# A change to a kernel

A Trainium2 kernel in Tile. Each change is traced through the code before it is run; then its result is given, and at the end why.

## The inputs

From the reference program:

~~~python
D_MODEL = 2048
BATCH = 1
SEQ = 256
DEPTH = 1
MIX_WIDTH = D_MODEL
ATTN_WIDTH = MIX_WIDTH // 2
CONV_WIDTH = MIX_WIDTH - ATTN_WIDTH
HEAD_DIM = 128
N_HEADS = ATTN_WIDTH // HEAD_DIM
CONV_GROUP = 128
N_CONV_GROUPS = CONV_WIDTH // CONV_GROUP
CONV_K = 3
IN_WIDTH = 3 * ATTN_WIDTH + 3 * CONV_WIDTH
MOBA_BLOCK = 256
MOBA_TOPK = 3
Q_CHUNK = 32
D_FF = 5632
FFN_CONV_K = 3
EPS = 1e-6
NEG_INF = -1e30
kernel_name = "hybrid_moba_shortconv_convffn_block"
_drawn_inputs = setup_inputs
def setup_inputs(seed: int = 0) -> dict:
    key = jax.random.key(seed)
    ks = jax.random.split(key, 20)
    f32 = jnp.float32
    nrm = lambda k, shape, s: jax.random.normal(k, shape, f32) * s
    gain = lambda k, shape: 1.0 + 0.02 * jax.random.normal(k, shape, f32)
    return {
        "x": jax.random.normal(ks[0], (BATCH, SEQ, D_MODEL), f32),
        "c": jax.random.normal(ks[1], (BATCH, D_MODEL), f32),
        "w_ada": nrm(ks[2], (DEPTH, D_MODEL, 6 * D_MODEL), 0.5 * D_MODEL ** -0.5),
        "b_ada": nrm(ks[3], (DEPTH, 6 * D_MODEL), 0.02),
        "norm1_g": gain(ks[4], (DEPTH, D_MODEL)),
        "w_in": nrm(ks[5], (DEPTH, D_MODEL, IN_WIDTH), D_MODEL ** -0.5),
        "q_norm_g": gain(ks[6], (DEPTH, HEAD_DIM)),
        "k_norm_g": gain(ks[7], (DEPTH, HEAD_DIM)),
        "conv_w": nrm(ks[8], (DEPTH, CONV_K, CONV_WIDTH), CONV_K ** -0.5),
        "conv_b": nrm(ks[9], (DEPTH, CONV_WIDTH), 0.02),
        "attn_out_g": gain(ks[10], (DEPTH, ATTN_WIDTH)),
        "conv_out_g": gain(ks[11], (DEPTH, CONV_WIDTH)),
        "w_out": nrm(ks[12], (DEPTH, MIX_WIDTH, D_MODEL), MIX_WIDTH ** -0.5),
        "norm2_g": gain(ks[13], (DEPTH, D_MODEL)),
        "w_ffn_up": nrm(ks[14], (DEPTH, D_MODEL, 2 * D_FF), D_MODEL ** -0.5),
        "ffn_conv_w": nrm(ks[15], (DEPTH, FFN_CONV_K, 2 * D_FF), FFN_CONV_K ** -0.5),
        "ffn_conv_b": nrm(ks[16], (DEPTH, 2 * D_FF), 0.02),
        "w_ffn_down": nrm(ks[17], (DEPTH, D_FF, D_MODEL), D_FF ** -0.5),
    }
def setup_inputs(seed=0):
    import zlib
    import numpy as np
    out = dict(_drawn_inputs(seed))
    spreads = {}
    factors = {'norm1_g': 7.366,
     'q_norm_g': 8.0,
     'k_norm_g': 8.0,
     'conv_b': 8.0,
     'attn_out_g': 8.0,
     'conv_out_g': 8.0,
     'norm2_g': 8.0,
     'ffn_conv_b': 8.0}
    for name, (base, spread) in spreads.items():
        noise = np.random.default_rng([zlib.crc32(name.encode()), seed]).standard_normal(out[name].shape)
        drawn = base * np.exp(spread * noise) if base else spread * noise
        out[name] = __import__('jax').numpy.asarray(drawn.astype(out[name].dtype))
    for name, factor in factors.items():
        out[name] = (out[name] * factor).astype(out[name].dtype)
    return out
~~~

## The kernel

This version passes the check below. Parts that the changes do not touch are left out, as marked.

~~~python
from contextlib import ExitStack
import concourse.bass as bass
import concourse.tile as tile
from concourse import mybir
from concourse.masks import make_identity
from concourse._compat import with_exitstack
F32 = mybir.dt.float32
F32R = mybir.dt.float32r
AF = mybir.ActivationFunctionType
ALU = mybir.AluOpType
AX = mybir.AxisListType
P = 128
D = 2048
S = 256
NK = D // P
ATT = 1024
HD = 128
NH = 8
DFF = 5632
EPS = 1e-6
SCALE = HD ** -0.5
NEG = -1e30
SH1, SC1, G1, SH2, SC2, G2 = range(6)
CFG = {'plan': [['a', 0, 6], ['b', 0, 6], ['u', 6, 7], ['d', [[1, 's'], [0, 's'], [3, 's'], [2, 'AB'], [4, 's']]],
          ['u', 7, 11], ['d', [[6, 's'], [5, 'AB'], [8, 's'], [7, 'AB'], [9, 'AB']]], ['u', 11, 17],
          ['d', [[11, 's'], [10, 'AB'], [13, 's'], [12, 'AB'], [15, 's'], [14, 'AB']]], ['u', 17, 22]],
 'last': 16,
 'gate_rows': [30, 32, 34, 36, 38, 40, 46, 48, 50, 52, 54, 56, 58, 60, 62, 64],
 'unit_act': [0, 1, 2, 3, 4, 5, 6, 7],
 'join': [[-17, -14], [-10, -6]],
 'ada': [[2, 0, 2048, False, 26, 22], [5, 0, 2048, False, 40, 32],
         [0, 8, 512, True, 11, 12], [3, 8, 512, False, 55, 7], [4, 0, 1024, False, 23, 22], [0, 4, 512, True, 4, 6],
         [0, 12, 512, False, 17, 4], [1, 4, 512, False, 4, 6], [4, 12, 512, False, 67, 8], [1, 8, 1024, False, 9, 8],
         [4, 8, 512, False, 64, 8], [3, 0, 1024, False, 46, 10]],
 'bufs': [38, 6, 6, 3, 5],
 'early': [[0, 8], [0, 4], [1, 8], [1, 4]],
 'early_ada': [[1, 0, 128, True], [0, 0, 128, True], [1, 1, 128, True], [0, 1, 128, True], [1, 2, 256, True],
               [0, 2, 256, True]],
 'early_loads': [('a0.0', 0, 8), ('a0.0', 8, 16), ('a1.0', 0, 8), ('a1.0', 8, 16), ('w0', 0, 1), ('w0', 1, 2),
 ('w0', 2, 4), ('w1', 0, 2), ('a2.0', 0, 8), ('a2.0', 8, 16), ('a3.0', 0, 8), ('a3.0', 8, 16),
 ('w1', 2, 4), ('w2', 0, 4), ('w3', 0, 4), ('a4.0', 0, 8), ('a4.1', 0, 8), ('w4', 0, 4),
 ('a5.0', 0, 8), ('a5.1', 0, 8), ('w5', 0, 4)],
 'early_seq': ['raw 1', 'ada 0 0 0 8', 'ada 0 0 8 16', 'adev 0', 'cols 0', 'raw 2 3', 'x0', 'ada 1 0 0 8', 'rT',
 'x1', 'hf 0', 'tr 6 7', 'norm 4', 'hv 0 0 1', 'ada 1 0 8 16', 'adev 1', 'cols 1', 'hh 0', 'hl 0',
 'hi 0 1 2', 'lo 0 0 1', 'mm c0 0 01', 'mm c1 0 01', 'lo 0 1 2', 'mm c0 0 2', 'mm c1 0 2', 'norm 5',
 'hi 0 2 4', 'lo 0 2 4', 'mm x0 0', 'norm 6 7', 'hi 1 0 2', 'lo 1 0 2', 'ev c0', 'mm x1 0', 'ev c1',
 'mm v0 0', 'ada 2 0 0 16', 'adev 2', 'cols 2', 'hf 1', 'ev x0', 'ada 3 0 0 8', 'mm v1 0',
 'ada 3 0 8 16', 'adev 3', 'cols 3', 'hh 1', 'hl 1', 'hi 2 0 4', 'lo 2 0 4', 'mm x1 1', 'hi 3 0 4',
 'lo 3 0 4', 'ev x1', 'mm v0 1', 'mm v1 1', 'ev v0', 'norm 1 2 3', 'mm c0 1', 'hi 1 2 4',
 'lo 1 2 4', 'ev v1', 'mm c1 1', 'ev c0', 'ada 4 0 0 8', 'mm x0 1', 'ev c1', 'ada 4 1 0 8',
 'adev 4', 'cols 4', 'split 4', 'ev x0', 'mm g0 0', 'mm g0 1', 'ada 5 0 0 8', 'mm g1 0',
 'ada 5 1 0 8', 'adev 5', 'cols 5', 'ch 2 3', 'ev g0', 'mm g1 1', 'split 5', 'ev g1'],
 'turns': [['q', 0, 2], ['q', 2, 4], ['c', 2, 4], ['k', 0, 4],
           ['g', 2, 4], ['x', 2, 4], ['x', 4, 8], ['v', 2, 4], ['g1', 4, 8], ['k1', 4, 8], ['v0', 4, 8], ['c', 4, 8],
           ['g0', 4, 8], ['v1', 4, 8], ['q1', 4, 8], ['q0', 4, 16], ['k0', 4, 8], ['k0', 8, 16], ['v0', 8, 16],
           ['q1', 8, 12], ['q1', 12, 16], ['k1', 8, 16], ['v1', 8, 16], ['c0', 8, 16], ['x0', 8, 16], ['g0', 8, 16],
           ['x1', 8, 16], ['c1', 8, 16], ['g1', 8, 16]],
 'fill': [[3, 12]],
 'fill_at': [0, 14, 11],
 'tr3': 0,
 'keep': {},
 'taps': [1, 0, 0],
 'sslag': 1,
 'split': 8,
 'heads': [2, 8, 8, 4, 5, 5, 4, 4],
 'head_steps': [1, 1, 2, 3, 5],
 'conv': [[1, 3, 3, 3, 5, 8, 8, 8], [1, 2, 3, 2, 2, 3, 5, 5]],
 'qk': [[3, 5], [3, 7]],
 'norms': [52, 55],
 'x1': 47,
 'fcols': 14,
 'vload': 17,
 'slag': [[1, 3], [4, 9]],
 'hold': [1, 1, 0],
 'evac': [1, 1, 1],
 'sq': [5, 8, 2],
 'tr': [4, 7, 3],
 'part': 2,
 'up': [0, 1, 3],
 'gate': [-10, -9, -2, -1],
 'cls': {'add': 2,
         'h2_rest': 1,
         'att_n': 1,
         'qk_norm': 0,
         'out_norm': 0,
         'cols': -1,
         'conv_q': 0,
         'att_q': -1,
         'up_gate': 2,
         'hold_a': 2,
         'spread': 1,
# ... lines 92 to 145 left out
):
    nc = tc.nc
    mm = nc.tensor.matmul
    act = nc.scalar.activation
    V = nc.vector
    const = ctx.enter_context(tc.tile_pool(name="const", bufs=1))
    sb = ctx.enter_context(tc.tile_pool(name="sb", bufs=1))
    ps = ctx.enter_context(tc.tile_pool(name="ps", bufs=1, space=bass.MemoryType.PSUM))
    ctx.enter_context(tc.manual_schedule())
    def bank(name):
        return ps.tile([P, 512], F32, tag="b", bufs=8, name=name)
    N_T2K, N_T1K, N_RAW, N_HL, N_T4K = CFG["bufs"]
    def t2k(name, dt=F32):
        return sb.tile([P, 512], dt, tag="t2k", bufs=N_T2K, name=name)
    def t1k(name, dt=F32):
        return sb.tile([P, 256], dt, tag="t1k", bufs=N_T1K, name=name)
    def small(n, name):
        return sb.tile([P, n], F32, tag="small", bufs=16, name=name, padded_shape=[P, 32])
    def t4k(name, dt=F32):
        return sb.tile([P, 1024], dt, tag="t4k", bufs=N_T4K, name=name)
    def rows(t, srcs, queue):
        at = 0
        for src, r in srcs:
            queue.dma_start(t[at:at + r, :], src)
            at += r
    def by_p(v):
        return v.rearrange("(r p) -> r p", p=P)
# ... lines 173 to 176 left out
    ident = const.tile([P, P], F32, name="ident")
    make_identity(nc, ident)
    ones = const.tile([P, P], F32, name="ones")
    nc.vector.memset(ones, 1.0)
    onesr = const.tile([P, P], F32R, name="onesr")
    V.tensor_copy(onesr, ones)
    mask = const.tile([P, P], F32, name="mask")
# ... lines 184 to 186 left out
    maskb, identb = (const.tile([P, P], mybir.dt.bfloat16, name=n) for n in ("maskb", "identb"))
# ... lines 188 to 190 left out
    def to_cols(v, n, name):
        p = bank("pv_" + name)
        nc.tensor.transpose(p[:, :n], v[:n, :], ident[:n, :n])
        t = const.tile([P, n], F32, name=name)
        act(t, p[:, :n], AF.Copy)
        return t
    def rsqrt_a(ss, n, scale):
        m, t = small(n, "rsm"), small(n, "rst")
        V.tensor_scalar(m, ss, scale, EPS, op0=ALU.mult, op1=ALU.add)
        act(t, m, AF.Sqrt)
        return m, t
    def rsqrt_b(r, m, t):
        V.reciprocal(out=r, in_=t)
        V.scalar_tensor_tensor(out=t, in0=r, scalar=-0.5, in1=r, op0=ALU.mult, op1=ALU.mult)
        V.tensor_tensor(out=t, in0=t, in1=m, op=ALU.mult)
        V.scalar_tensor_tensor(out=r, in0=t, scalar=1.5, in1=r, op0=ALU.add, op1=ALU.mult)
    def rsqrt(r, ss, n, scale):
        rsqrt_b(r, *rsqrt_a(ss, n, scale))
    pending, ready = [], []
    def want(issue):
        pending.append(issue)
    etiles = {}
    def load_next():
        while pending and isinstance(pending[0], tuple) and pending[0][0] in etiles:
            key, issue = pending.pop(0)
            issue(etiles[key])
        if not pending:
            return
        e = pending.pop(0)
        if e is None:
            return
        if isinstance(e, Ada):
            e.home()
            return
        t = sb.tile([P, 4, 512], F32, tag="raw", bufs=N_RAW, name="raw")
        if isinstance(e, tuple):
            etiles[e[0]] = t
            e[1](t)
        else:
            e(t)
            ready.append(t)
    def take():
        t = ready.pop(0)
        return t
    def w_load(w, k0, nk, cols):
        def issue(t):
            if len(cols) == 1:
                a, n = cols[0]
                nc.sync.dma_start(
                    t[:, :nk, :n], w[0, k0 * P:(k0 + nk) * P, a:a + n].rearrange("(k p) f -> p k f", p=P))
            else:
                at = 0
                for a, n in cols:
                    nc.sync.dma_start(
                        t[:, :nk, at:at + n],
                        w[0, k0 * P:(k0 + nk) * P, a:a + n].rearrange("(k p) f -> p k f", p=P))
                    at += n
        return issue
    splits, halfway = [], []
    held = []
    def split_hi(nk, gate=None):
        t = held.pop(0) if nk == "B" else take()
        n = {"A": 3, "B": 4}.get(nk, nk)
        if gate is not None:
            w = t[:, :nk]
            V.tensor_tensor(out=w, in0=w, in1=gB[gate].unsqueeze(1).to_broadcast([P, nk, 512]), op=ALU.mult)
        hi = sb.tile([P, 4, 512], F32R, tag="hi", bufs=N_HL, name="hi")
        act(hi[:, :n], t[:, :n], AF.Copy)
        if nk == "A":
            b = sb.tile([P, 4, 512], F32, tag="raw", bufs=N_RAW, name="sums")
# ... lines 261 to 265 left out
    def split_lo():
        t, hi, half = halfway.pop(0)
        nk = {"A": 3, "B": 4}.get(half, half)
        lo = sb.tile([P, 4, 512], F32R, tag="lo", bufs=N_HL, name="lo")
        V.tensor_tensor(out=lo[:, :nk], in0=t[:, :nk], in1=hi[:, :nk].bitcast(F32), op=ALU.subtract)
        splits.append((hi, lo))
        load_next()
    csil = const.tile([P, NK], F32, name="csil")
    crep = const.tile([P, NK, 32], F32, name="crep")
    A1 = const.tile([P, NK], F32, name="A1")
    B1 = const.tile([P, NK], F32, name="B1")
    A2 = const.tile([P, NK], F32, name="A2")
    B2 = const.tile([P, NK], F32, name="B2")
    class Ada:
        def __init__(self, part, c0, n, pe):
            self.part, self.c0, self.n, self.pe = part, c0, n, pe
            self.rows = 2048 // n
            self.tiles = NK // self.rows
            self.nch = n // P
            self.acc = None
            self.two = []
        def want(self, r, i=0, n=0):
            a = self.part * D + self.c0 * P
            k0 = r * self.rows
            n = n or self.rows
            def issue(t):
                nc.sync.dma_start(self.view(t)[:, i:n], w_ada[0, (k0 + i) * P:(k0 + n) * P, a:a + self.n]
                                  .rearrange("(k p) f -> p k f", p=P))
            return issue
        def home(self):
            what = f"ada{self.part}_{self.c0}"
            self.acc = sb.tile([P, 4, 512], F32, tag="raw", bufs=N_RAW, name=what).rearrange("p a b -> p (a b)")
            nc.gpsimd.memset(self.acc, 0.0)
            a = self.part * D + self.c0 * P
            nc.gpsimd.dma_start(self.acc[0:1, :], b_ada[0:1, a:a + self.n])
        def view(self, t):
            return t.rearrange("p a b -> p (a b)").rearrange("p (k f) -> p k f", f=self.n)
        def consume(self, r, t=None, js=None):
            t = self.view(take() if t is None else t)
            if r == 0 and self.acc is None:
                what = f"ada{self.part}_{self.c0}"
                self.acc = (bank(what) if self.pe else t4k(what) if self.n > 512 else t2k(what))[:, :self.n]
            for j in js or range(self.rows):
                i = self.rows * r + j
# ... lines 310 to 321 left out
        def gate(self):
            return self.part in (G1, G2)
        def evac(self):
            if self.pe:
                ev = t2k(f"adae{self.part}_{self.c0}")[:, :self.n]
                act(ev, self.acc, AF.Copy)
                self.acc = ev
        def sum_rows(self):
            p = bank(f"adab{self.part}")
            for j in range(4):
                q = slice(32 * j, 32 * j + 32)
                mm(p[q, :], ones[:, :32], self.acc[:, 512 * j:512 * j + 512], start=True, stop=True,
                   tile_position=(0, 32 * j))
            r = t2k(f"adar{self.part}")
            act(r, p, AF.Copy)
            for j in range(4):
                nc.gpsimd.dma_start(gsum[self.part == G2:(self.part == G2) + 1, 512 * j:512 * j + 512],
                                    r[32 * j:32 * j + 1, :])
        def spread(self):
            i = int(self.part == G2)
            nc.gpsimd.dma_start(self.acc, gsum[i:i + 1, :].to_broadcast([P, D]))
            for f in range(4):
                gB[self.part, f] = self.acc[:, 512 * f:512 * f + 512]
        def cols(self, bare=False):
            m = self.nch
            z = small(8, "adaz")[:, :m]
            for h in range(0, m, 4):
                n = min(4, m - h)
                p = bank(f"adac{self.part}_{self.c0}")
                for k in range(n):
                    nc.tensor.transpose(p[:, k * P:(k + 1) * P], self.acc[:, (h + k) * P:(h + k + 1) * P], ident)
# ... lines 353 to 356 left out
                else:
                    for k in range(n):
                        act(self.acc[:, (h + k) * P:(h + k + 1) * P], p[:, k * P:(k + 1) * P], AF.Copy,
                            accum_out=z[:, h + k:h + k + 1])
            done.update((self.part, self.c0 + k) for k in range(m))
            b = bcol[:, self.part * NK + self.c0:self.part * NK + self.c0 + m]
            s = slice(self.c0, self.c0 + m)
            if bare:
                return z, b
# ... lines 366 to 371 left out
    gsum = nc.dram_tensor("gate_sums", (2, D), F32, kind="Internal").ap()
    gB = {}
    slots, tasks, extra = [], {}, {}
    def at(i, f, *a):
        tasks.setdefault(i, []).append((CFG["cls"].get(f.__name__, 0), f, a))
    done = set()
    now = [0]
# ... lines 379 to 381 left out
    QK = ["q0", "k0", "v0", "q1", "k1", "v1"]
    CV = ["c0", "x0", "g0", "c1", "x1", "g1"]
    COL = {"q0": 0, "q1": 1, "k0": 2, "k1": 3, "v0": 4, "v1": 5, "g0": 6, "g1": 7, "c0": 8, "c1": 9,
           "x0": 10, "x1": 11}
    def halves(v):
        return v[:, :256], v[:, 256:]
    def mm_tok(key, hi, lo, kts, nk, first, last, by_t=False, halves=False):
        if first:
            mainp[key] = [bank(f"m{key}{t}") for t in range(3 if halves else 2)]
        parts = [(0, 0, slice(0, 512))]
        parts += [(1, 1, slice(0, 256)), (1, 2, slice(256, 512))] if halves else [(1, 1, slice(0, 512))]
# ... lines 393 to 403 left out
    def evac_in(f):
        if in_last.get(f) == now[0]:
            done.add(f)
        for t in range(2):
            p = mainp[f][t]
            if (f, t) not in pacc:
                pacc[f, t] = t2k(f"pa_{f}{t}")
                act(pacc[f, t], p, AF.Copy)
            else:
                V.tensor_tensor(out=pacc[f, t], in0=p, in1=pacc[f, t], op=ALU.add)
    in_last = {}
    def pair_load(k, f):
        def issue(t):
            nc.sync.dma_start(t.rearrange("p (k h) f -> p k (h f)", k=2),
                              w_in[0, k * P:(k + 2) * P, COL[f] * 512:COL[f] * 512 + 1024]
                              .rearrange("(k p) f -> p k f", p=P))
        return issue
    EARLY = [tuple(e) for e in CFG["early"]]
    def block_load(n, a, b):
        k, c = EARLY[n]
        def issue(t):
            nc.sync.dma_start(t[:, a:b].rearrange("p a b -> p (a b)"),
                              w_in[0, k * P:(k + 1) * P, (c + a) * 512:(c + b) * 512])
        return issue
# ... lines 428 to 441 left out
    for i, (fs, k) in enumerate(turns):
        def near(f, d):
            u = uses[f]
            n = u.index(i) + d
            return 0 <= n < len(u) and abs(u[n] - i) <= CFG["keep"].get(f, CFG["near"])
        def go(hi, lo, fs=fs, k=k, new=[not near(f, -1) for f in fs], end=[not near(f, 1) for f in fs]):
            m = 4 // len(fs)
            for h, f in enumerate(fs):
                mm_tok(f, hi[:, h::len(fs)], lo[:, h::len(fs)], [hT[k + j] for j in range(m)], m, new[h], end[h])
# ... lines 451 to 456 left out
    N_IN = len(slots)
    mixT = {}
    x1, x1T = {}, {}
    ss2 = const.tile([P, 4, 2], F32, name="ss2")
    rAC = {}
    def load_x():
        for t in range(2):
            for f in range(4):
                x1[t, f] = t2k(f"x1_{t}{f}")
                nc.sync.dma_start(x1[t, f], x[0, t * P:(t + 1) * P, f * 512:(f + 1) * 512])
    def evac_a(f):
        done.add("ea")
        for t in range(2):
            y = t2k(f"y{f}{t}")
            V.scalar_tensor_tensor(out=y, in0=mainp["A", f][t], scalar=rAC["A"][:, t:t + 1], in1=gB[G1, f],
                                   op0=ALU.mult, op1=ALU.mult)
            V.tensor_tensor(out=x1[t, f], in0=y, in1=x1[t, f], op=ALU.add)
    ya = {}
    def hold_a(f):
        assert ("A", f) in done
        for t in range(2):
            ya[t, f] = t2k(f"y{f}{t}")
            act(ya[t, f], mainp["A", f][t], AF.Copy, scale=rAC["A"][:, t:t + 1])
    def evac_out(f):
        assert ("C", f) in done
        done.add(f"ev{f}")
        for t in range(2):
            y = ya[t, f]
            V.scalar_tensor_tensor(out=y, in0=mainp["C", f][t], scalar=rAC["C"][:, t:t + 1], in1=y,
                                   op0=ALU.mult, op1=ALU.add)
            V.tensor_tensor(out=y, in0=y, in1=gB[G1, f], op=ALU.mult)
            V.tensor_tensor(out=x1[t, f], in0=y, in1=x1[t, f], op=ALU.add)
    def sq_out(f):
        assert f"ev{f}" in done
        done.add(f"sq{f}")
        for t in range(2):
            act(t2k("x1s"), x1[t, f], AF.Square, accum_out=ss2[:, f, t:t + 1])
    def rows_of(t, f):
        return out[0, t * P:(t + 1) * P, f * 512:(f + 1) * 512]
    def spill(f):
        assert f"sq{f}" in done and f"tr{f}" in done
        for t in range(2):
            nc.scalar.dma_start(rows_of(t, f), x1.pop((t, f)))
    def unspill(f):
        for t in range(2):
            x1[t, f] = t2k(f"x1_{t}{f}")
            nc.sync.dma_start(x1[t, f], rows_of(t, f))
    def tr_out(f):
        assert f"ev{f}" in done
        done.add(f"tr{f}")
        for h in range(2):
            p = bank(f"x1t{f}{h}")
            for k in range(2):
                for t in range(2):
                    nc.tensor.transpose(p[:, k * 256 + t * P:k * 256 + (t + 1) * P],
                                        x1[t, f][:, (2 * h + k) * P:(2 * h + k + 1) * P], ident)
            x1T[f * 2 + h] = t2k(f"x1T{f}{h}")
            act(x1T[f * 2 + h], p, AF.Copy)
    def ss_part():
        assert {"sq0", "sq1", "sq2"} <= done
        done.add("part")
        V.tensor_reduce(out=ss2[:, 3], in_=ss2[:, :3].rearrange("p f t -> p t f"), axis=AX.X, op=ALU.add)
        V.tensor_scalar(ss2[:, 3], ss2[:, 3], 1.0 / D, EPS, op0=ALU.mult, op1=ALU.add)
        act(small(2, "pre"), ss2[:, 3], AF.Sqrt)
# ... lines 521 to 523 left out
        def go(hi, lo, part=part, f=f, k=k, tf=n == len(seq) - 1):
            mm_tok((part, f), hi, lo, [mixT[k + j] for j in range(4)], 4, k % 8 == 0, k % 8 == 4, tf, (part, f) == ("C", 3))
            if k % 8 == 4:
                done.add((part, f))
# ... lines 528 to 538 left out
    N_OUT = len(slots)
    h2T, gT, zp = {}, {}, {}
    nrm = {}
    def evac_c(f):
# ... lines 543 to 546 left out
        y = [t2k(f"z{f}{t}") for t in range(2)]
        def one(t, s, i):
            V.scalar_tensor_tensor(out=y[t][:, s], in0=g[i][:, :s.stop - s.start], scalar=r[:, t:t + 1], in1=gB[G1, f][:, s],
                                   op0=ALU.mult, op1=ALU.mult)
            if i == 2:
                V.scalar_tensor_tensor(out=ss2[:, 3, 1:2], in0=q[:, 1:2], scalar=1.0 / D, in1=ss2[:, 3, 1:2],
                                       op0=ALU.mult, op1=ALU.add)
            V.tensor_tensor(out=x1[t, f][:, s], in0=y[t][:, s], in1=x1[t, f][:, s], op=ALU.add)
            act(t2k("x1s")[:, s], x1[t, f][:, s], AF.Square, accum_out=q[:, i:i + 1])
        def root(t, i):
            V.scalar_tensor_tensor(out=m[:, t:t + 1], in0=q[:, i:i + 1], scalar=1.0 / D, in1=ss2[:, 3, t:t + 1],
                                   op0=ALU.mult, op1=ALU.add)
            act(nrm["t"][:, t:t + 1], m[:, t:t + 1], AF.Sqrt)
# ... lines 560 to 567 left out
    def diag(t):
        r = nrm["r"][:, t:t + 1]
        rsqrt_b(r, nrm["m"][:, t:t + 1], nrm["t"][:, t:t + 1])
        nrm["d", t] = t1k("n2d")[:, :P]
        V.tensor_scalar(nrm["d", t], ident, r, None, op0=ALU.mult)
# ... lines 573 to 587 left out
    def h2_rest(ks):
        h2_chunks(ks, rB[0])
    def h2_chunks(ks, rB):
        assert all((part, c) in done for part in (SC2, SH2) for c in ks)
# ... lines 592 to 624 left out
    def pair(t):
        return t.rearrange("p (k t) -> p k t", k=2)
# ... lines 627 to 649 left out
    ub, uy = {}, {}
    def up_sum(grp, one):
        new = grp not in ub
        if one:
# ... lines 654 to 675 left out
    def up_conv(grp):
        uy[grp] = [t2k(f"uy{grp}") for _ in range(2)]
        for w in range(2):
            conv3(ub[grp][w], uy[grp][w], fcols[:3], fcols[3], w * 44 + 2 * grp, CFG["taps"][1] if grp < CFG["taps"][2] else 0)
        del ub[grp]
    def up_silu(grp):
        act(uy[grp][0], uy[grp][0], AF.Silu)
# ... lines 683 to 701 left out
        hi, lo = t2k(f"gh{grp}", F32R), t2k(f"gl{grp}", F32R)
# ... lines 703 to 708 left out
    def fold(f):
        return f >= CFG["fold"]
# ... lines 711 to 724 left out
    def gate_down(f):
        done.add(f"gd{f}")
        for t in range(2):
            V.tensor_tensor(out=dacc[t, f], in0=dacc[t, f], in1=gB[G2, f], op=ALU.mult)
            V.tensor_tensor(out=x1[t, f], in0=dacc[t, f], in1=x1[t, f], op=ALU.add)
    scr = nc.dram_tensor("down_sums", (2, 8, P, 512), F32, kind="Internal").ap()
    begun, summed = set(), set()
    def evac_sum(seg, cp, j):
        p, y = mainp["U", seg, cp][j], t2k("pu")
        if j in CFG["unit_act"]:
            act(y, p, AF.Copy)
        else:
            V.tensor_copy(y, p)
        if (cp, j) in summed:
            nc.gpsimd.dma_start(scr[cp, j], y, accum_op=ALU.add)
        else:
            nc.gpsimd.dma_start(scr[cp, j], y)
        summed.add((cp, j))
    joined = {}
    def join_load(cp):
        joined[cp] = [t2k("ju") if (cp, j) in summed else None for j in range(8)]
        for j, y in enumerate(joined[cp]):
            if y is not None:
                nc.sync.dma_start(y, scr[cp, j])
    def join_sum(cp):
        p2, q3, p1, q4, q7, q6, q5, x22 = joined.pop(cp)
        sub, add = ALU.subtract, ALU.add
        if p1 is not None:
            for o, x, y, f in ((q6, q6, p1, sub), (p2, p2, p1, add), (q7, q6, q7, sub), (q6, q6, q5, sub),
                               (q4, q4, q7, sub), (q7, q7, q5, sub), (q3, q3, q6, add), (x22, x22, q7, add)):
                V.tensor_tensor(out=o, in0=x, in1=y, op=f)
        for t, n, y in ((0, 0, p2), (0, 1, q3), (1, 0, q4), (1, 1, x22)):
            dacc[t, 2 * cp + n] = y
    STD = {(0, 0): 0, (0, 1): 1, (1, 0): 3, (1, 1): 7}
    USE = {"s": (0, 1, 3, 7), "A": (0, 1, 2), "B": (3, 4, 5, 6)}
# ... lines 760 to 776 left out
        def go(hi, lo):
            st = gS[grp][half == "B"]
            for low in (False, True):
                for n, j in enumerate(USE[half]):
                    key, (a, b) = (seg, cp, j), st[n]
                    if low:
                        mm(bank_of(key), a, lo[:, n], start=False, stop=j in ends)
                    else:
                        mm(bank_of(key), a, hi[:, n], start=key not in begun, stop=False)
                        begun.add(key)
                        mm(bank_of(key), b, hi[:, n], start=False, stop=False)
        return go
    def bank_of(key):
        seg, cp, j = key
        m = mainp.setdefault(("U", seg, cp), {})
        if j not in m:
            m[j] = bank(f"u{j}")
        return m[j]
    UNITS = {grp for ph in CFG["plan"] if ph[0] == "d" for grp, kind in ph[1] if kind != "s"}
    def pair_w(grp, cp):
        def issue(t):
            nc.sync.dma_start(t.rearrange("p (k h) f -> p k (h f)", k=2),
                              w_down[0, 2 * grp * P:(2 * grp + 2) * P, cp * 1024:(cp + 1) * 1024]
                              .rearrange("(k p) f -> p k f", p=P))
        return issue
    cut = [CFG["split"]]
    UP_SLOTS, LATE = [], set()
    def up_slots(grp, ka, kb, one, hold):
        for k in range(ka, kb, 4):
            def go(hi, lo, k=k):
# ... lines 807 to 835 left out
            slots.append((w_load(w_up, k, 4, [(grp * 256, 256), (DFF + grp * 256, 256)]), 4, go))
        at(len(slots), up_sum, grp, one)
        if kb == NK:
            lag = CFG["up0"][grp] if grp < len(CFG["up0"]) else [0, 1, 1] if grp == 21 else CFG["up"]
            for n, f in zip(lag, (up_conv, up_silu, up_gate)):
                at(len(slots) + hold + n, f, grp)
    def down_slots(seg, groups):
        for cp in range(2):
            run = [(grp, h) for grp, kind in groups for h in kind]
            last = {j: i for i, (_, h) in enumerate(run) for j in USE[h]}
            for i, (grp, h) in enumerate(run):
                ends = [j for j in USE[h] if last[j] == i]
                go = down_std(seg, cp, grp, ends) if h == "s" else down_unit(seg, cp, grp, h, ends)
                slots.append((pair_w(grp, cp) if h != "B" else None, 4 if h == "s" else h, go))
                LATE.add(len(slots))
                for j in ends:
                    at(len(slots), evac_sum, seg, cp, j)
    for n, (what, *a) in enumerate(CFG["plan"]):
# ... lines 854 to 856 left out
        for grp in range(*a):
            ka, kb = {"a": (0, CFG["split"]), "b": (CFG["split"], NK), "u": (0, NK)}[what]
            then = CFG["plan"][n + 1] if n + 1 < len(CFG["plan"]) and grp == a[1] - 1 else "u"
            hold = 0
            if then[0] == "d" and grp > 5 and grp not in (g for g, _ in then[1]):
                hold = 2 * sum(len(kind) for _, kind in then[1])
            up_slots(grp, ka, kb, what == "a" and grp < CFG["direct"], hold)
# ... lines 864 to 878 left out
        def go(hi, lo, f=f, k=k, n=n):
            last = k + n == kb
            mm_tok(("D", f), hi, lo, [gT[k + j] for j in range(n)], n, k == ka, last, last, f == 3)
# ... lines 882 to 887 left out
    def spread_loads(g, a, span, late=0):
        for r in range(g.tiles):
            s = a + (r // 2 * 2 if (g.part, g.c0) in CFG["twos"] else r) * span // g.tiles
            if g.part == G2:
                s = UP_SLOTS[CFG["gate_rows"][r]]
# ... lines 893 to 899 left out
        else:
            at(s + 2, g.cols)
        ready_at.update({(g.part, g.c0 + k): s + 2 for k in range(g.nch)})
    early_ada = [Ada(*e) for e in CFG["early_ada"]]
    for g in early_ada:
        ready_at.update({(g.part, g.c0 + k): 0 for k in range(g.nch)})
    def h_chunks(ks):
        assert all((part, k) in done for k in ks for part in (SC1, SH1))
        for k in ks[::2]:
            t, hi, lo = t2k("hf"), t2k(f"h{k}", F32R), t2k(f"hl{k}", F32R)
            for j in range(2):
                s = slice(j * 256, (j + 1) * 256)
                act(t[:, s], xnT[k // 2][:, s], AF.Identity, scale=A1[:, k + j:k + j + 1], bias=B1[:, k + j:k + j + 1])
                hT[k + j] = hi[:, s], lo[:, s]
            act(hi, t, AF.Copy)
            V.tensor_tensor(out=lo, in0=t, in1=hi.bitcast(F32), op=ALU.subtract)
    fill = []
    for part, c0 in CFG["fill"]:
        g = Ada(part, c0, 512, True)
        fill += [(g, r) for r in range(g.tiles)]
    n0, n1, n2 = CFG["fill_at"]
    extra.setdefault(N_OUT - 1, []).extend(fill[:n0])
    fill_a, fill_b = fill[n0:n0 + n1], fill[n0 + n1:n0 + n1 + n2]
    for i, (g, r) in enumerate(fill):
        if i >= n0 + n1 + n2:
            extra.setdefault(N_OUT + (i - n0 - n1 - n2) // 2, []).append((g, r))
        if r == g.tiles - 1:
            a = N_OUT + 1 + max(0, (i - n0 - n1 - n2) // 2)
            at(a, g.evac)
            at(a + 1, g.cols)
            ready_at.update({(g.part, g.c0 + k): a + 1 for k in range(4)})
    for part, c0, n, pe, a, span, *late in CFG["ada"]:
        spread_loads(Ada(part, c0, n, pe), a, span, *late)
    by_slot = {}
    for k in range(max(g.c0 + g.nch for g in early_ada), NK):
        by_slot.setdefault(max(ready_at[SC1, k], ready_at[SH1, k]) + CFG["h_lag"], []).append(k)
    for i, ks in by_slot.items():
# ... lines 937 to 940 left out
    ssq = const.tile([P, 32], F32, name="ssq")
    rqk = const.tile([P, 32], F32, name="rqk")
    ssA = const.tile([P, 2], F32, name="ssA")
    def col(which, t, h):
        return (h // 4) * 16 + (0 if which == "q" else 8) + t * 4 + h % 4
    def qk_stat(f):
        which, half = f[0], int(f[1])
        done.add(f + "s")
        assert f in done
        for t in range(2):
            y = t2k("sqj")
            for j in range(4):
                i = col(which, t, 4 * half + j)
                act(y[:, j * P:(j + 1) * P], pacc[f, t][:, j * P:(j + 1) * P], AF.Square,
                    accum_out=ssq[:, i:i + 1])
    def qk_rs(half):
        return ssq[:, 16 * half:16 * half + 16], rqk[:, 16 * half:16 * half + 16]
    rs = {}
    def qk_root(half):
        assert f"q{half}s" in done and f"k{half}s" in done
        rs[half] = rsqrt_a(qk_rs(half)[0], 16, 1.0 / HD)
    def qk_norm(half):
        rsqrt_b(qk_rs(half)[1], *rs[half])
        done.add(f"qk{half}")
        i = col("q", 0, 4 * half)
        V.tensor_scalar(rqk[:, i:i + 8], rqk[:, i:i + 8], SCALE, None, op0=ALU.mult)
        for t in range(2):
            i = col("k", t, 4 * half)
            for j in range(4):
                y = pacc[f"k{half}", t][:, j * HD:(j + 1) * HD]
                act(y, y, AF.Copy, scale=rqk[:, i + j:i + j + 1])
    att = {}
    ssC = const.tile([P, 2], F32, name="ssC")
    def att_t(h):
        assert f"qk{h // 4}" in done
        p = bank(f"at{h}")
        for i, w in enumerate("qk"):
            for t in range(2):
                nc.tensor.transpose(p[:, i * 256 + t * P:i * 256 + (t + 1) * P],
                                    pacc[f"{w}{h // 4}", t][:, (h % 4) * P:(h % 4 + 1) * P], ident)
        qT, kT = t1k("qT"), t1k("kT")
        act(qT, p[:, :256], AF.Copy, scale=gain["q"])
        act(kT, p[:, 256:], AF.Copy, scale=gain["k"])
        att[h] = [qT, kT]
    def att_s(h):
        qT, kT = att[h]
        p = bank(f"as{h}")
        mm(p[:, :128], qT[:, :128], kT[:, :128], start=True, stop=False)
        mm(p[:, :128], identb, maskb, start=False, stop=True)
# ... lines 990 to 1000 left out
    def att_n(h):
        s, z, _ = att[h]
        r = small(2, "r")
        V.reciprocal(out=r, in_=z)
        act(s[:, :128], s[:, :128], AF.Copy, scale=r[:, 0:1])
        act(s[:, 128:], s[:, 128:], AF.Copy, scale=r[:, 1:2])
        att[h] = (s,)
    def att_p(h):
        s, = att[h]
        p = bank(f"ap{h}")
        for j in range(3):
            nc.tensor.transpose(p[:, j * P:(j + 1) * P], s[:, j * P:(j + 1) * P], ident)
        pt = t2k("pt")[:, :384]
        act(pt, p[:, :384], AF.Copy)
        att[h] = pt, None, None, None
    def att_o(h):
        assert f"v{h // 4}" in done
        pt, *_, none = att[h]
        assert none is None and len(_) == 2
        p = bank(f"ao{h}")
        v = [pacc[f"v{h // 4}", t][:, (h % 4) * P:(h % 4 + 1) * P] for t in range(2)]
        mm(p[:, :256], v[0], pt[:, :256], start=True, stop=False)
        mm(p[:, 128:256], v[1], pt[:, 256:], start=False, stop=True)
        both = h // 2 in two
        if not both:
            two[h // 2] = t2k("my"), t2k("sq")
        y, q = two[h // 2]
        one = slice(h % 2 * 256, h % 2 * 256 + 256)
        act(y[:, one], p[:, :256], AF.Copy, scale=gain["A"][:, h:h + 1])
        act(q[:, one], p[:, :256], AF.Square)
        if both:
            hi, lo = t2k("mixh", F32R), t2k("mixl", F32R)
# ... lines 1033 to 1037 left out
    def ss_cols(w):
        p = bank("ss" + w)
        n = sums[w].shape[1] // 256
        for t in range(2):
            for j in range(n):
                a = j * 256 + t * P
                mm(p[:, t:t + 1], sums[w][:, a:a + P], ones[:, 0:1], start=j == 0, stop=j == n - 1)
        V.tensor_copy(ssA if w == "A" else ssC, p[:, :2])
        done.add("ss" + w)
    def add_square(w, q, first, last):
        if first:
            sums[w] = q
            return
        V.tensor_tensor(out=sums[w], in0=sums[w], in1=q, op=ALU.add)
        if last:
            if CFG["sslag"]:
                at(now[0] + CFG["sslag"], ss_cols, w)
            else:
                ss_cols(w)
    def att_q(h):
        assert h % 2 and h in mixT and h - 1 in mixT
        done.update((f"ss{h - 1}", f"ss{h}"))
        add_square("A", two[h // 2][1], len([1 for g in range(8) if f"ss{g}" in done]) == 2,
                   all(f"ss{g}" in done for g in range(8)))
    def out_norm(w, s):
        assert "ss" + w in done
        r = const.tile([P, 2], F32, name="r" + w)
        rsqrt(r, s, 2, 1.0 / ATT)
        rAC[w] = r
    for half in range(2):
# ... lines 1068 to 1073 left out
        for j in range(4):
            h = 4 * half + j
            for i, f in zip([0] + CFG["head_steps"], (att_t, att_s, att_n, att_p, att_o, att_q)):
                if f is not att_q:
                    at(n + CFG["heads"][h] + i, f, h)
                elif j % 2:
# ... lines 1080 to 1082 left out
    def conv_p(half):
        assert f"c{half}" in done and f"x{half}" in done
        done.add(f"p{half}")
        for t in range(2):
            a, b = pacc[f"c{half}", t], pacc[f"x{half}", t]
            V.tensor_tensor(out=a, in0=a, in1=b, op=ALU.mult)
    def tr_tok(f, h):
        p = bank(f"tr{f}{h}")
        for k in range(2):
            for t in range(2):
                nc.tensor.transpose(p[:, k * 256 + t * P:k * 256 + (t + 1) * P],
                                    pacc[f, t][:, (2 * h + k) * P:(2 * h + k + 1) * P], ident)
        return p
    def conv_c(half, h):
        assert f"p{half}" in done
        p, c = t2k("cp"), t2k("cv")
        act(p, tr_tok(f"c{half}", h), AF.Copy)
        i = 4 * half + 2 * h
        conv3(p, c, gain["cw"], gain["cb"], i, CFG["taps"][0])
        cv[half, h] = c
    def conv_g(half, h):
        assert f"g{half}" in done
        done.add(f"gm{half}{h}")
        V.tensor_tensor(out=cv[half, h], in0=tr_tok(f"g{half}", h), in1=cv[half, h], op=ALU.mult)
    def conv_m(half, h):
        assert f"gm{half}{h}" in done
        c = cv.pop((half, h))
        hi, lo, y = t2k("mixh", F32R), t2k("mixl", F32R), t2k("my")
        for k in range(2):
            i, s = 4 * half + 2 * h + k, slice(k * 256, (k + 1) * 256)
            act(y[:, s], c[:, s], AF.Copy, scale=gain["C"][:, i:i + 1])
            mixT[8 + i] = hi[:, s], lo[:, s]
        act(hi, y, AF.Copy)
        act(c, c, AF.Square)
        V.tensor_tensor(out=lo, in0=y, in1=hi.bitcast(F32), op=ALU.subtract)
        cq[half, h] = c
    def conv_q(half):
        done.add(f"cq{half}")
        for h in range(2):
            add_square("C", cq.pop((half, h)), half == 0 and h == 0, half == 1 and h == 1)
# ... lines 1123 to 1133 left out
    at(CFG["norms"][1], out_norm, "C", ssC)
    at(CFG["x1"], load_x)
    LA = CFG["la"]
    consume = []
    for key, a, b in CFG["early_loads"]:
        if key[0] == "w" and int(key[1:]) < len(EARLY):
            want((key, block_load(int(key[1:]), a, b)))
        elif key[0] == "w":
            want(slots[int(key[1:])][0])
        else:
            g, r = key[1:].split(".")
            want((key, early_ada[int(g)].want(int(r), a, b)))
    for i in range(len(EARLY), len(slots)):
        if i == N_OUT:
            consume += [("a", g, r) for g, r in fill_a + fill_b]
        e = [("a", g, r) for g, r in extra.get(i, [])]
        w = [("w", i + LA)] if i + LA < len(slots) else []
        consume += e + w if i in CFG["x_first"] else w + e
# ... lines 1152 to 1157 left out
    for t in range(2):
        r = sb.tile([P, 4, 512], F32, tag="hi", bufs=N_HL, name="xr").rearrange("p a b -> p (a b)")
        nc.sync.dma_start(r, x[0, t * P:(t + 1) * P, :])
        xr.append(r)
    for _ in range(N_RAW):
        load_next()
    ccol = to_cols(vc, 16, "ccol")
    act(csil, ccol, AF.Silu)
    V.tensor_copy(crep, csil.unsqueeze(2).to_broadcast([P, NK, 32]))
    s2 = small(2, "n1t")
    junk = sb.tile([P, 4, 512], F32, tag="lo", bufs=N_HL, name="j1").rearrange("p a b -> p (a b)")
    for t in range(2):
        act(junk, xr[t], AF.Square, accum_out=s2[:, t:t + 1])
    xnT, xnP = {}, {}
    def xn_tr(*js, ts=(0, 1)):
        for t in ts:
            for j in js:
                if j not in xnP:
                    xnP[j] = bank(f"xn{j}")
                for k in range(2):
                    nc.tensor.transpose(xnP[j][:, k * 256 + t * P:k * 256 + (t + 1) * P],
                                        xr[t][:, (2 * j + k) * P:(2 * j + k + 1) * P], ident)
    xn_tr(1, 2, 3, 4, 5, ts=(0,))
    vbc = to_cols(vb, nb, "vbc")
    g1n, bcol = vbc[:, 0:16], vbc[:, 16:112]
    xn_tr(1, 2, 3, 4, 5, ts=(1,))
    r1 = small(2, "n1r")
    rsqrt(r1, s2, 2, 1.0 / D)
    diags = [t1k("n1d")[:, :P] for _ in range(2)]
    for d, t in zip(diags, range(2)):
        V.tensor_scalar(d, ident, r1[:, t:t + 1], None, op0=ALU.mult)
    def xn_raw(*js):
        for j in js:
            xnT[j] = t2k(f"xnT{j}")
            act(xnT[j], xnP.pop(j), AF.Copy)
    def xn_norm(*js):
        for j in js:
            v = xnP.pop(j) if j in xnP else xnT[j]
            if j not in xnT:
                xnT[j] = t2k(f"xnT{j}")
            V.tensor_tensor(out=pair(xnT[j]), in0=pair(v), in1=rT.unsqueeze(1).to_broadcast([P, 2, 256]), op=ALU.mult)
    one = {"sp": {}, "h": {}}
    def first_h(k, v):
        one["h"][k] = t1k("hf")
        V.tensor_scalar(one["h"][k], v, A1[:, k:k + 1], bcol[:, SH1 * NK + k:SH1 * NK + k + 1], op0=ALU.mult, op1=ALU.add)
    def first_hi(k, z):
        hT[k] = halves(t2k(f"h{k}", F32R))
        act(hT[k][0], one["h"][k], AF.Identity, bias=z)
    def first_lo(k, z):
        V.scalar_tensor_tensor(out=hT[k][1], in0=one["h"][k], scalar=z, in1=hT[k][0].bitcast(F32),
                               op0=ALU.add, op1=ALU.subtract)
    def e_split(n, a, b, on_v):
        if n not in one["sp"]:
            one["sp"][n] = [sb.tile([P, 4, 512], F32R, tag=g, bufs=N_HL, name=g) for g in ("hi", "lo")]
        w, (hi, lo) = etiles[f"w{n}"], one["sp"][n]
        if on_v:
            V.tensor_copy(hi[:, a:b], w[:, a:b])
        else:
            act(hi[:, a:b], w[:, a:b], AF.Copy)
    def e_lo(n, a, b):
        w, (hi, lo) = etiles[f"w{n}"], one["sp"][n]
        V.tensor_tensor(out=lo[:, a:b], in0=w[:, a:b], in1=hi[:, a:b].bitcast(F32), op=ALU.subtract)
        if b == 4:
            load_next()
    def e_mm(f, k, n, terms, begin, end):
        hi, lo = one["sp"][n]
        h = COL[f] % 4
        if begin:
            mainp[f] = [bank(f"m{f}{t}") for t in range(2)]
        for i in terms:
            w, v = ((hi, 0), (hi, 1), (lo, 0))[i]
            for t in range(2):
                mm(mainp[f][t], hT[k][v][:, t * P:(t + 1) * P], w[:, h], start=begin and i == 0, stop=end and i == 2)
    seq = CFG["early_seq"]
    opened = set()
    zs = {}
    for pos, tok in enumerate(seq):
        what, *a = tok.split()
        if what == "mm":
            f, k, *terms = a
            n = {v: m for m, v in enumerate(EARLY)}[int(k), COL[f] // 4 * 4]
            rest = [e.split() for e in seq[pos + 1:] if e.split()[:2] in (["mm", f], ["ev", f])]
            e_mm(f, int(k), n, [int(c) for c in terms[0]] if terms else [0, 1, 2], f not in opened,
                 not rest or rest[0][0] == "ev")
            opened.add(f)
        elif what == "ev":
            opened.remove(a[0])
            evac_in(a[0])
        elif what in ("hi", "hv"):
            n, i, j = map(int, a)
            e_split(n, i, j, what == "hv")
        elif what == "lo":
            e_lo(*map(int, a))
        elif what == "ada":
            g = early_ada[int(a[0])]
            r, i, j = (list(map(int, a[1:])) + [0, 0, g.rows])[:3] if len(a) == 1 else map(int, a[1:])
            g.consume(r, etiles[f"a{a[0]}.{r}"], list(range(i, j)))
        elif what == "adev":
            early_ada[int(a[0])].evac()
        elif what == "cols":
            g = early_ada[int(a[0])]
            z = g.cols(g.part == SH1 and g.n == P)
            if z:
                zs[g.c0] = z[0]
        elif what == "x0":
            xn0 = bank("xn0")
            for k in range(2):
                for t in range(2):
                    mm(xn0[:, k * 256 + t * P:k * 256 + (t + 1) * P], xr[t][:, k * P:(k + 1) * P], diags[t],
                       start=True, stop=True)
        elif what == "x1":
            xn1 = t1k("xn1")
            act(xn1, xn0[:, 256:], AF.Copy)
        elif what == "rT":
            pr = bank("n1b")
            for t in range(2):
                mm(pr[:, t * P:(t + 1) * P], ones, diags[t], start=True, stop=True)
            rT = t1k("n1rT")
            act(rT, pr[:, :256], AF.Copy)
        elif what == "tr":
            xn_tr(*map(int, a))
        elif what == "raw":
            xn_raw(*map(int, a))
        elif what == "norm":
            xn_norm(*map(int, a))
        elif what == "hf":
            first_h(int(a[0]), xn0[:, :256] if a[0] == "0" else xn1)
        elif what == "hh":
            first_hi(int(a[0]), zs[int(a[0])])
        elif what == "hl":
            first_lo(int(a[0]), zs[int(a[0])])
        elif what == "ch":
            h_chunks(list(map(int, a)))
        elif what == "split":
            split_hi(slots[int(a[0])][1])
            split_lo()
        else:
            assert False, tok
    assert not opened, opened
    vecs = []
    def load_v():
        v1, vf = t1k("v1")[:, :P], t2k("vf")
        rows(v1, [(by_p(norm2_g[0]), 16), (conv_w[0].rearrange("k (r p) -> (k r) p", p=P), 24),
                  (by_p(conv_b[0]), 8), (by_p(attn_out_g[0]), 8), (by_p(conv_out_g[0]), 8),
                  (q_norm_g, 1), (k_norm_g, 1)], nc.gpsimd)
        vecs.append(v1)
        for k, src in enumerate((fcw[0, 0], fcw[0, 1], fcw[0, 2], fcb[0])):
            vecs.append(vf[:, k * P:(k + 1) * P])
            rows(vecs[-1], [(by_p(src), 88)], nc.gpsimd)
    fcols, gain = [], {}
    def ffn_cols():
        v1c = to_cols(vecs[0], 66, "v1c")
        gain.update(n2=v1c[:, 0:16], cw=[v1c[:, 16 + 8 * k:24 + 8 * k] for k in range(3)], cb=v1c[:, 40:48],
                    A=v1c[:, 48:56], C=v1c[:, 56:64], q=v1c[:, 64:65], k=v1c[:, 65:66])
        for k, v in enumerate(vecs[1:]):
            fcols.append(to_cols(v, 88, f"fc{k}"))
    at(CFG["vload"], load_v)
    at(CFG["vload"] + CFG["fcols"], ffn_cols)
    for i in range(len(EARLY), len(slots)):
        more = i + LA < len(slots)
        hi_late = i == N_OUT or i in CFG["hi_late"] or i in LATE
        last = i in CFG["x_first"]
        if more and not hi_late and not last:
            split_hi(slots[i + LA][1], gated.get(i + LA))
        now[0] = i
        todo = sorted(tasks.pop(i, []), key=lambda e: e[0])
        for c, f, a in todo:
            if c < 2:
                f(*a)
        if more and hi_late and not last:
            split_hi(slots[i + LA][1], gated.get(i + LA))
        if more and not last:
            split_lo()
        for c, f, a in todo:
            if c == 2:
                f(*a)
        hi, lo = splits.pop(0)
        slots[i][2](hi, lo)
        for g, r in extra.get(i, []):
            g.consume(r)
        if more and last:
            split_hi(slots[i + LA][1], gated.get(i + LA))
            split_lo()
    for i in sorted(tasks):
        for _, f, a in sorted(tasks[i], key=lambda e: e[0]):
            f(*a)
_INS = ['x', 'c', 'w_ada', 'b_ada', 'norm1_g', 'w_in', 'q_norm_g', 'k_norm_g', 'conv_w', 'conv_b',
        'attn_out_g', 'conv_out_g', 'w_out', 'norm2_g', 'w_ffn_up', 'ffn_conv_w', 'ffn_conv_b',
        'w_ffn_down']
_OUTS = [((1, 256, 2048), 'float32')]
def kernel(**inputs):
# ... lines 1349 to 1355 left out
    for name in _INS:
        a = _np.ascontiguousarray(inputs[name])
        arrays[f"in_{name}_dram"] = a
        args.append(nc.dram_tensor(f"in_{name}_dram", a.shape, _mybir.dt.from_np(a.dtype), kind="ExternalInput").ap())
    for i, (shape, dtype) in enumerate(_OUTS):
        dt = _mybir.dt.from_np(_np.dtype(dtype))
        args.append(nc.dram_tensor(f"out_{i}_dram", shape, dt, kind="ExternalOutput").ap())
# ... lines 1363 to 1368 left out
~~~

## The check

Each version is built for the chip and then run in the instruction-level simulator with its race detector on. The run must end, and the outputs must be finite and agree with the reference within bounds. A version can fail by a data race, a semaphore race, a deadlock, NaN or inf, wrong values, a read of memory that it has not written, or a refusal by the build. The simulator fills memory that was never written with NaN and refuses most reads of bytes that still belong to an earlier tile. Tile gives a tile its slot at its first write; tiles of one tag take their slots in the order in which the code first writes them, while other ready work may be reordered; a deadlock over slots is found when the kernel is built.

## Change 1, to the kernel above

~~~diff
--- before.py
+++ after.py
@@ -38,18 +38,19 @@
                [0, 2, 256, True]],
  'early_loads': [('a0.0', 0, 8), ('a0.0', 8, 16), ('a1.0', 0, 8), ('a1.0', 8, 16), ('w0', 0, 1), ('w0', 1, 2),
  ('w0', 2, 4), ('w1', 0, 2), ('a2.0', 0, 8), ('a2.0', 8, 16), ('a3.0', 0, 8), ('a3.0', 8, 16),
- ('w1', 2, 4), ('w2', 0, 4), ('w3', 0, 4), ('a4.0', 0, 8), ('a4.1', 0, 8), ('w4', 0, 4),
- ('a5.0', 0, 8), ('a5.1', 0, 8), ('w5', 0, 4)],
- 'early_seq': ['raw 1', 'ada 0 0 0 8', 'ada 0 0 8 16', 'adev 0', 'cols 0', 'raw 2 3', 'x0', 'ada 1 0 0 8', 'rT',
- 'x1', 'hf 0', 'tr 6 7', 'norm 4', 'hv 0 0 1', 'ada 1 0 8 16', 'adev 1', 'cols 1', 'hh 0', 'hl 0',
- 'hi 0 1 2', 'lo 0 0 1', 'mm c0 0 01', 'mm c1 0 01', 'lo 0 1 2', 'mm c0 0 2', 'mm c1 0 2', 'norm 5',
- 'hi 0 2 4', 'lo 0 2 4', 'mm x0 0', 'norm 6 7', 'hi 1 0 2', 'lo 1 0 2', 'ev c0', 'mm x1 0', 'ev c1',
- 'mm v0 0', 'ada 2 0 0 16', 'adev 2', 'cols 2', 'hf 1', 'ev x0', 'ada 3 0 0 8', 'mm v1 0',
- 'ada 3 0 8 16', 'adev 3', 'cols 3', 'hh 1', 'hl 1', 'hi 2 0 4', 'lo 2 0 4', 'mm x1 1', 'hi 3 0 4',
- 'lo 3 0 4', 'ev x1', 'mm v0 1', 'mm v1 1', 'ev v0', 'norm 1 2 3', 'mm c0 1', 'hi 1 2 4',
- 'lo 1 2 4', 'ev v1', 'mm c1 1', 'ev c0', 'ada 4 0 0 8', 'mm x0 1', 'ev c1', 'ada 4 1 0 8',
- 'adev 4', 'cols 4', 'split 4', 'ev x0', 'mm g0 0', 'mm g0 1', 'ada 5 0 0 8', 'mm g1 0',
- 'ada 5 1 0 8', 'adev 5', 'cols 5', 'ch 2 3', 'ev g0', 'mm g1 1', 'split 5', 'ev g1'],
+ ('w2', 3, 4), ('w3', 0, 2), ('w2', 0, 3), ('w1', 2, 4), ('w3', 2, 4), ('a4.0', 0, 8),
+ ('a4.1', 0, 8), ('w4', 0, 4), ('a5.0', 0, 8), ('a5.1', 0, 8), ('w5', 0, 4)],
+ 'early_seq': ['raw 1', 'ada 0 0 0 8', 'ada 0 0 8 16', 'adev 0', 'cols 0', 'raw 2 3', 'x0 0', 'hf 0',
+ 'ada 1 0 0 8', 'rT', 'x0 1', 'x1', 'hv 0 0 1', 'ada 1 0 8 16', 'adev 1', 'tr 6 7', 'cols 1',
+ 'hh 0', 'hl 0', 'hi 0 1 2', 'lo 0 0 1', 'mm c0 0 01', 'mm c1 0 01', 'lo 0 1 2', 'mm c0 0 2',
+ 'mm c1 0 2', 'norm 4 5', 'hi 0 2 4', 'lo 0 2 4', 'mm x0 0', 'hi 1 0 2', 'norm 6 7', 'lo 1 0 2',
+ 'ev c0', 'mm x1 0', 'ev c1', 'ada 2 0 0 16', 'adev 2', 'cols 2', 'hf 1', 'mm v0 0', 'ada 3 0 0 8',
+ 'mm v1 0 0', 'ada 3 0 8 16', 'adev 3', 'mm v1 0 12', 'cols 3', 'hh 1', 'hl 1', 'ev x0', 'hi 2 3 4',
+ 'lo 2 3 4', 'hi 3 0 2', 'lo 3 0 2', 'mm x1 1', 'mm v0 1', 'hi 2 0 3', 'lo 2 0 3', 'ev x1',
+ 'mm v1 1', 'ev v0', 'norm 1 2 3', 'mm c0 1', 'hi 1 2 4', 'lo 1 2 4', 'ev v1', 'mm c1 1',
+ 'hi 3 2 4', 'lo 3 2 4', 'ev c0', 'ada 4 0 0 8', 'mm x0 1', 'ev c1', 'ada 4 1 0 8', 'adev 4',
+ 'cols 4', 'split 4', 'ev x0', 'mm g0 0', 'mm g0 1', 'ada 5 0 0 8', 'mm g1 0', 'ada 5 1 0 8',
+ 'adev 5', 'cols 5', 'ch 2 3', 'ev g0', 'mm g1 1', 'split 5', 'ev g1'],
  'turns': [['q', 0, 2], ['q', 2, 4], ['c', 2, 4], ['k', 0, 4],
            ['g', 2, 4], ['x', 2, 4], ['x', 4, 8], ['v', 2, 4], ['g1', 4, 8], ['k1', 4, 8], ['v0', 4, 8], ['c', 4, 8],
            ['g0', 4, 8], ['v1', 4, 8], ['q1', 4, 8], ['q0', 4, 16], ['k0', 4, 8], ['k0', 8, 16], ['v0', 8, 16],
@@ -1196,7 +1197,7 @@
             if j not in xnT:
                 xnT[j] = t2k(f"xnT{j}")
             V.tensor_tensor(out=pair(xnT[j]), in0=pair(v), in1=rT.unsqueeze(1).to_broadcast([P, 2, 256]), op=ALU.mult)
-    one = {"sp": {}, "h": {}}
+    one, lows = {"sp": {}, "h": {}}, {}
     def first_h(k, v):
         one["h"][k] = t1k("hf")
         V.tensor_scalar(one["h"][k], v, A1[:, k:k + 1], bcol[:, SH1 * NK + k:SH1 * NK + k + 1], op0=ALU.mult, op1=ALU.add)
@@ -1217,7 +1218,8 @@
     def e_lo(n, a, b):
         w, (hi, lo) = etiles[f"w{n}"], one["sp"][n]
         V.tensor_tensor(out=lo[:, a:b], in0=w[:, a:b], in1=hi[:, a:b].bitcast(F32), op=ALU.subtract)
-        if b == 4:
+        lows[n] = lows.get(n, 0) + b - a
+        if lows[n] == 4:
             load_next()
     def e_mm(f, k, n, terms, begin, end):
         hi, lo = one["sp"][n]
@@ -1260,8 +1262,9 @@
             if z:
                 zs[g.c0] = z[0]
         elif what == "x0":
-            xn0 = bank("xn0")
-            for k in range(2):
+            if not xnT.get("0"):
+                xn0 = xnT["0"] = bank("xn0")
+            for k in map(int, a):
                 for t in range(2):
                     mm(xn0[:, k * 256 + t * P:k * 256 + (t + 1) * P], xr[t][:, k * P:(k + 1) * P], diags[t],
                        start=True, stop=True)
~~~

### Trace

1. The diff, in order.
 - `early_loads`: `w2` is split into (3,4) and (0,3), and `w3` into (0,2) and (2,4). `w1` (2,4) moves behind `w2` (0,3). Tag `raw`, sync queue.
 - `early_seq`: `x0` becomes `x0 0` and `x0 1`, and `hf 0`, `tr 6 7`, the norms, `hf 1`, `mm v0 0`, `mm v1 0` and `ev x0` move. `mm v1 0` becomes terms `0` and `12`. The `hi`/`lo` pieces of blocks 2 and 3 are re-cut. Tags `hi`, `lo`, `t1k`, `t2k`, and PSUM tag `b`.
 - `lows` counts finished rows per block, and `e_lo` calls `load_next()` when the count reaches 4.
 - The `x0` branch keeps its bank under `xnT["0"]` and loops over the named `k` only.

2. Loads. `N_RAW` is 6, so the six opening calls place a0.0, a1.0, w0, w1, a2.0 and a3.0. The next call issues a3.0 (8,16) and opens w2 with (3,4). The one after it opens w3 with (0,2). The third issues w2 (0,3), w1 (2,4) and w3 (2,4), then opens a4.0. Does a piece get read before its load is issued? `hi 2 3 4` and `hi 3 0 2` come after the first two calls. `hi 2 0 3`, `hi 1 2 4` and `hi 3 2 4` come after `lo 0 2 4`, whose count 1+1+2 = 4 makes the third call. The call inside `consume` is in lines left out, so its exact place is not guessed. On the printed calls, each piece is issued before its reader.

3. The new counter. Block 0 adds 1, 1, 2; block 1 adds 2, 2; block 2 adds 1, 3; block 3 adds 2, 2. Each reaches 4 exactly once, so four calls come from `e_lo`. Under the old `b == 4` test, `lo 2 3 4` would have fired too early; the count prevents that. The raw slot of w2 has no reader left after `lo 2 0 3`. This closes.

4. Columns read by `e_mm`, with `h = COL[f] % 4`. x1 at k=1 reads w2 row 3, written by `hi 2 3 4` and `lo 2 3 4`. v0 and v1 at k=1 read w3 rows 0 and 1, written by `hi 3 0 2` and `lo 3 0 2`. c0, c1 and x0 at k=1 read rows 0 to 2 after `lo 2 0 3`. g0 and g1 read rows 2 and 3 of w1 and w3 after their late pieces. `mm v1 0 0` starts the group with term 0; `12` continues with `begin` False. No row is read unwritten.

5. Tags `hi` and `lo` have 3 slots. `hi` holds xr0, xr1 and hi0. hi1 is first written at `hi 1 0 2`, after `x0 0`, `x0 1` and `tr 6 7` have read xr. hi2 takes the other xr slot. hi3 takes hi0's slot, whose last reader is `mm x1 0`. `split 4` takes hi2's after `mm x0 1`. These close.

6. The split `x0`. `hf 0` reads `xn0[:, :256]`, and `x0 0` writes columns 0 to 255 for both t. `cols 0` precedes it for A1. Then `x0 1` writes columns 256 to 511 of the same bank while VectorE may read it: is this a collision? The Trainium skill says that TensorE and VectorE in one bank and quadrant collide whatever the columns, but both accesses are to one tile and Tile tracks PSUM dependencies by bank, so the write waits for the read. The `start=True` of `x0 1` clears bits and not data. `xnT["0"]` does not collide with the integer keys. `not xnT.get("0")` rests on a tile being truthy, on which no printed line bears.

7. Banks of tag `b`, where `bufs=8` and each tile `[P, 512]` F32 is a whole bank. The skill's PSUM page gives 8 banks per partition, so there are no more. Walk:
 - after `raw 1`: xn2 to xn5, 4 live; `raw 2 3` leaves 2.
 - `x0 0`: 3; the ada 1 accumulator: 4; `rT` raises it to 5 and returns to 4.
 - `x1` frees xn0: 3; `adev 1`: 2; `tr 6 7`: 4; `cols 1` passes 5 and returns to 4.
 - c0 and c1 each take two: 8. Exactly full.
 - `norm 4 5` frees two: 6; x0: 8; `norm 6 7`: 6; `ev c0`: 4; x1: 6; `ev c1`: 4.

8. Continue. Live: x0 two, x1 two. `ada 2` and `cols 2` each take one and return it: 4. `mm v0 0`: 6. `ada 3 0 0 8` opens an accumulator, since `early_ada[3]` is `[0, 1, 128, True]` and `consume` has `bank(what) if self.pe`: 7. `mm v1 0 0` loops `for t in range(2)` and first writes two banks: 8, then 9. Which bank can be returned? x0 needs `ev x0`, x1 and v0 need their later `ev`, and the accumulator needs `adev 3`, which needs `ada 3 0 8 16`. All of these stand after the ninth write. In the old list `ev x0` stood before `ada 3 0 0 8`, giving x1 2, v0 2, accumulator 1, v1 2 = 7.

9. Can reordering rescue it? Suppose the second half of ada 3 runs ahead of v1's second bank, and `adev 3` frees the accumulator. Then x0, x1, v0 and v1 hold all 8. `cols 3` runs `p = bank(...)` for its transpose and needs a ninth. `ev x0` could release two, but `evac_in` first writes `t2k(f"pa_{f}{t}")` there, because x0 has no `pacc` yet. Before it in code, `hh 1` first writes `t2k(f"h{k}", F32R)` with `bias=z`, and z comes out of `cols 3`. Tiles of tag `t2k` are first written in code order, so pa_x00 waits for h1, h1 for z, z for the adac bank, and that bank for pa_x00. The evacuations of x1, v0 and v1 stand later still. The unprinted lines of `cols` choose between branches after the transpose, and the transpose itself is printed. The cycle remains.

10. Weighing. Loads, row counts, block slots and the split `xn0` close. The PSUM slots do not: nine banks are wanted where eight exist, first at `mm v1 0 0`, and even with reordering again at `cols 3`. It is certain on every schedule and is met when slots are assigned, before any value is computed. The forecast is a deadlock over slots found by the build.

Verdict before the run: it deadlocks (chance of passing: 4 in 100).

### Result

The version deadlocked.

~~~text
DeadlockException: Deadlock detected!
Tile mv11_370 (needed by I-372, InstMatmult from kernel.py::1232) is waiting for a slot of tag 'b' of pool 'ps' (bufs=8); all of that tag's slots are held by ada0_1_360, mv00_352, mv01_353, mv10_369, mx00_291, mx01_292, mx10_311, mx11_312.
Tile raw_381 (needed by I-382, InstDMACopy from kernel.py::418) is waiting for a slot of tag 'raw' (without tag= or offset=, a tile's tag is its name) of pool 'sb' (bufs=6); all of that tag's slots are held by raw_113, raw_118, raw_192, raw_240, raw_289, raw_340.
If the tiles on a line above must be live at the same time, raise bufs= for their tag or give some of them another tag.
  line 1366, in kernel: with _tile.TileContext(nc) as tc:
~~~

## Trying a fix

Steps 8 and 9 found this fault. `mv11_370` is the second bank of `mm v1 0 0`, the ninth of tag `b`; its eight holders are the accumulator `ada0_1_360` and the pairs of v0, x0 and x1, plus `mv10_369`. The moved `'ev x0'` set it off, and `raw_381` merely waits behind it.

~~~diff
--- before.py
+++ after.py
@@ -46,5 +46,5 @@
  'mm c1 0 2', 'norm 4 5', 'hi 0 2 4', 'lo 0 2 4', 'mm x0 0', 'hi 1 0 2', 'norm 6 7', 'lo 1 0 2',
  'ev c0', 'mm x1 0', 'ev c1', 'ada 2 0 0 16', 'adev 2', 'cols 2', 'hf 1', 'mm v0 0', 'ada 3 0 0 8',
- 'mm v1 0 0', 'ada 3 0 8 16', 'adev 3', 'mm v1 0 12', 'cols 3', 'hh 1', 'hl 1', 'ev x0', 'hi 2 3 4',
+ 'ev x0', 'mm v1 0 0', 'ada 3 0 8 16', 'adev 3', 'mm v1 0 12', 'cols 3', 'hh 1', 'hl 1', 'hi 2 3 4',
  'lo 2 3 4', 'hi 3 0 2', 'lo 3 0 2', 'mm x1 1', 'mm v0 1', 'hi 2 0 3', 'lo 2 0 3', 'ev x1',
  'mm v1 1', 'ev v0', 'norm 1 2 3', 'mm c0 1', 'hi 1 2 4', 'lo 1 2 4', 'ev v1', 'mm c1 1',
~~~

With `ev x0` before `mm v1 0 0`, seven live banks fall to five, v1 brings seven, and after `adev 3` the bank of `cols 3` again makes seven. `mm x0 0` is complete by then, so the evacuation needs nothing later. `pa_x00` and `pa_x01` now precede h1 in tag `t2k`, as in the passing order. The re-cut loads, counts and the split `x0` are kept. A hidden fault in later, unbuilt parts is the remaining risk. Chance of passing: 92 in 100.

The patched version passed the check.

The run confirms that the patched order builds, ends and agrees with the reference in the simulator; the patched version was not run on a chip. The patch cures the fault for the check. It gives up one part of the change, holding `ev x0` back until after `hl 1`. That `raw_381` "merely waits behind it" rests partly on left-out lines of `consume`; the pass, with every load unchanged, supports it.

## Why change 1 failed

The deciding rule is in the statement of the check and in the message: a first write waits while all slots of its tag are held, so in a fixed order the step that releases one of the held slots must be able to run without waiting for that write. Before the change, `'ev x0'` stood ahead of `'ada 3 0 0 8'` and `'mm v1 0'`, and seven banks were the most that stretch needed.

On a chip. The build stops while the instructions are being ordered, so no program exists and nothing reaches a chip.

The trace in hindsight. The forecast of a deadlock was right, and step 8 decided it. Step 2's closing sentence is false as worded: after the six opening calls, the only printed call before `hi 3 0 2` and `hi 2 0 3` is the one at `lo 0 2 4`, so calling it the third, and having each piece issued before its reader, needs two earlier calls from left-out lines. The pass of the patched version, which keeps the loads, bears those calls out. Step 9 is a rescue case that was not run; its `cols 3` leg rests partly on left-out lines of `cols`. Step 6 left the truth test of a tile open; the pass shows that it stops neither the build nor the run. The counter of step 3 and the split loads also stand in the patched version.

To carry over. When a hand-written issue order moves an evacuation behind new accumulators, recount the live PSUM banks at every first write against the tag's `bufs`. Where the count would pass `bufs`, check that the step that releases one of the held banks can run without waiting for the write that needs the slot.
